# A change to a kernel

A Trainium2 kernel in Tile for eight cores. Each change is traced through the code before it is run; then its result is given, and at the end why.

## The inputs

From the reference program:

~~~python
D_MODEL = 2048
BATCH = 1
SEQ = 256
DEPTH = 1
CTX_LEN = 256
GRID_W = 64
Q_BLOCK = 128
ROPE_THETA = 10000.0
EPS = 1e-6
ADA_CHUNKS = 6
A_HEADS = 16
A_KV_HEADS = 4
A_HEAD_DIM = 128
B_HEADS = 8
B_HEAD_DIM = 64
B_V_DIM = 2 * B_HEAD_DIM
A_Q = A_HEADS * A_HEAD_DIM
A_KV = A_KV_HEADS * A_HEAD_DIM
B_QK = B_HEADS * 2 * B_HEAD_DIM
B_V = B_HEADS * B_V_DIM
KV_WIDTH = 2 * A_KV + B_QK + B_V
IN_WIDTH = KV_WIDTH + A_Q + B_QK + 2 * D_MODEL
D_FF = -(-8 * D_MODEL // (3 * 256)) * 256
kernel_name = "hybrid_gqa_diffattn_prefix_dit_block"
_drawn_inputs = setup_float32
def setup_float32(seed: int = 0) -> dict:
    key = jax.random.key(0)
    ks = jax.random.split(key, 24)
    f32 = jnp.float32
    L = DEPTH
    def w(k, shape, fan_in, s=1.0):
        return jax.random.normal(k, shape, f32) * (s * fan_in ** -0.5)
    def gain(k, shape):
        return 1.0 + 0.05 * jax.random.normal(k, shape, f32)
    return {
        'x': jax.random.normal(ks[0], (BATCH, SEQ, D_MODEL), f32),
        'c': jax.random.normal(ks[1], (BATCH, D_MODEL), f32),
        'ctx': jax.random.normal(ks[2], (BATCH, CTX_LEN, D_MODEL), f32),
        'c_ctx': jax.random.normal(ks[3], (D_MODEL,), f32),
        'w_ada': w(ks[4], (L, D_MODEL, ADA_CHUNKS * D_MODEL), D_MODEL, 0.5),
        'b_ada': 0.02 * jax.random.normal(ks[5], (L, ADA_CHUNKS * D_MODEL), f32),
        'norm1_g': gain(ks[6], (L, D_MODEL)),
        'w_in': w(ks[7], (L, D_MODEL, IN_WIDTH), D_MODEL),
        'q_norm_a': gain(ks[8], (L, A_HEAD_DIM)),
        'k_norm_a': gain(ks[9], (L, A_HEAD_DIM)),
        'q_norm_b': gain(ks[10], (L, B_HEAD_DIM)),
        'k_norm_b': gain(ks[11], (L, B_HEAD_DIM)),
        'lam_q1': 0.1 * jax.random.normal(ks[12], (L, B_HEAD_DIM), f32),
        'lam_k1': 0.1 * jax.random.normal(ks[13], (L, B_HEAD_DIM), f32),
        'lam_q2': 0.1 * jax.random.normal(ks[14], (L, B_HEAD_DIM), f32),
        'lam_k2': 0.1 * jax.random.normal(ks[15], (L, B_HEAD_DIM), f32),
        'subln_g': gain(ks[16], (L, B_V_DIM)),
        'w_br_a': w(ks[17], (L, A_Q, D_MODEL), A_Q),
        'w_br_b': w(ks[18], (L, B_V, D_MODEL), B_V),
        'w_out': w(ks[19], (L, D_MODEL, D_MODEL), D_MODEL),
        'norm2_g': gain(ks[20], (L, D_MODEL)),
        'w_ff_gate': w(ks[21], (L, D_MODEL, D_FF), D_MODEL),
        'w_ff_up': w(ks[22], (L, D_MODEL, D_FF), D_MODEL),
        'w_ff_down': w(ks[23], (L, D_FF, D_MODEL), D_FF),
    }
def setup_float32(seed=0):
    import zlib
    import numpy as np
    out = dict(_drawn_inputs(seed))
    spreads = {}
    factors = {'norm1_g': 8.0,
     'q_norm_a': 8.0,
     'k_norm_a': 8.0,
     'q_norm_b': 8.0,
     'k_norm_b': 8.0,
     'lam_q1': 8.0,
     'lam_k1': 4.166,
     'lam_q2': 64.0,
     'lam_k2': 8.0,
     'subln_g': 7.505,
     'norm2_g': 3.681}
    for name, (base, spread) in spreads.items():
        noise = np.random.default_rng([zlib.crc32(name.encode()), seed]).standard_normal(out[name].shape)
        drawn = base * np.exp(spread * noise) if base else spread * noise
        out[name] = __import__('jax').numpy.asarray(drawn.astype(out[name].dtype))
    for name, factor in factors.items():
        out[name] = (out[name] * factor).astype(out[name].dtype)
    return out
def setup_inputs():
    return {k: jnp.asarray(v).astype(jnp.bfloat16) for k, v in setup_float32(0).items()}
~~~

## The kernel

This version passes the check below. Parts that the changes do not touch are left out, as marked.

~~~python
import math
import numpy as np
import ml_dtypes
import concourse.bass as bass
from concourse import mybir
BF = mybir.dt.bfloat16
F32 = mybir.dt.float32
F16 = mybir.dt.float16
AF = mybir.ActivationFunctionType
ALU = mybir.AluOpType
AX = mybir.AxisListType
C8 = ("core_a", "core_b", "hbm")
EPS = 1e-6
# ... lines 14 to 35 left out
def kernel(tc, ins, outs):
    nc = tc.nc
    V, A, P, T, S = nc.vector, nc.scalar, nc.gpsimd, nc.tensor, nc.sync
    SYNC = mybir.DependencyInfo(mybir.DependencyClass.Sync, mybir.DependencyReason.DATA)
    NOSYNC = mybir.DependencyInfo(mybir.DependencyClass.NoSync, mybir.DependencyReason.DATA)
    hist = []
    def wd(dst, src):
        d = S.dma_start(out=dst, in_=src)
        if len(hist) >= 8:
            tc.add_manual_dep(d.ins, hist[-LIMIT].ins.name, SYNC, reason="bound the loads in flight")
# ... lines 46 to 51 left out
    with tc.sbuf_pool(name="cst", bufs=1) as cst, \
# ... lines 53 to 56 left out
        def bank(name="pb"):
            return psp.tile([128, 512], F32, tag="b", name=name)
        def bankp(name="pp"):
            return ppp.tile([128, 512], F32, tag="p", name=name)
        def bankb(name="pbb"):
# ... lines 62 to 69 left out
        gss = cst.tile([128, 8, 2], F32, name="gss")
        bufA = cst.tile([128, 4112], BF, name="bufA")
        bufO = cst.tile([128, 8, 256], BF, name="bufO")
        bufB = cst.tile([128, 2, 8, 256], BF, name="bufB")
        hbuf = cst.tile([128, 8192], BF, name="hbuf")
        hT = hbuf[:, 0:4096].bitcast(F16).rearrange("p (k n) -> p k n", k=16)
        hcT = hbuf[:, 4096:8192].bitcast(F16).rearrange("p (k n) -> p k n", k=16)
        cg = bufA[:, 0:4096].bitcast(F16).rearrange("p (r k n) -> p r k n", r=8, k=16)
        xg = bufB[:].rearrange("p j r n -> p (j r n)").bitcast(F16).rearrange("p (r k n) -> p r k n", r=8, k=16)
        with tc.collective(replica_groups=GROUPS, shared_outs=[g1[:], gss[:], bufA[:], bufB[:], bufO[:]], sems=16) as cc:
            sem = list(cc.sems)
            def send(dst, src, pat="R p f -> S p R f", form="repeat"):
                s = sem.pop(0)
                inc = cc.remote_dma_broadcast_einops(dst, src, remote_sem=s, **{form: pat})
                return lambda **k: cc.wait_inc(s, inc, acquire=[dst], **k)
            def bcast(*a, block=False, **k):
                send(*a, **k)(block_collective=block)
# ... lines 87 to 90 left out
            tg = tgb[:].rearrange("p (a j n) -> p a j n", a=2, j=2)
            sq2 = cst.tile([128, 2, 256], F32, name="sq2")
# ... lines 93 to 97 left out
            ident = cst.tile([128, 128], BF, name="ident")
            identh = cst.tile([128, 128], F16, name="identh")
            grp = cst.tile([128, 128], F32, name="grp")
            mhalf = cst.tile([128, 16], F32, name="mhalf")
            ones = cst.tile([128, 128], F32, name="ones")
# ... lines 103 to 114 left out
            def warm(n, bk=bankp):
                pw_ = bk("warm")
                for _ in range(n):
                    T.matmul(pw_[:], identh[:], xst[:].rearrange("p i k n -> p (i k n)")[:, 0:512], start=True, stop=True)
# ... lines 119 to 162 left out
            EN = mybir.EngineType
            with tc.manual_schedule(engines={EN.PE, EN.DVE, EN.Activation, EN.Pool, EN.SP}):
# ... lines 165 to 211 left out
                warm(10)
# ... lines 213 to 216 left out
                for d in dB[:4]:
                    tc.add_manual_dep(d.ins, m1_done[-1].ins.name, SYNC, reason="the first exchanges go ahead of the loads")
                wait_x()
                wait_1()
                wait_c = send(cg.rearrange("p r k n -> p r (k n)"), xst[:, 1, :, :].rearrange("p k n -> p (k n)"))
                tc.add_manual_dep(cc.last_trigger.ins, dB[3].ins.name, SYNC, reason="the first loads go ahead of the exchange of ctx")
                V.scalar_tensor_tensor(out=A1[:], in0=g1[:, :, 1, :, :], scalar=1.0,
                                       in1=n1g.rearrange("p (r j) -> p r j", r=8).unsqueeze(3).to_broadcast([128, 8, 2, 2]),
                                       op0=ALU.add, op1=ALU.mult)
                def modulate(hdst, src, cond):
                    for k in range(16):
                        r, j = k // 2, k % 2
                        sca, shi = A1[:, r, j, cond:cond + 1], g1[:, r, 0, j, cond:cond + 1]
                        dst, s_ = hdst[:, k, :].rearrange("p (r n) -> p r n", r=8), src[:, :, k, :]
                        if k % 3 != 2:
                            V.tensor_scalar(out=dst, in0=s_, scalar1=sca, scalar2=shi, op0=ALU.mult, op1=ALU.add)
# ... lines 233 to 240 stand in the diff
                for k in range(0, 16, 4):
                    wd(wgt[ab][:, k:k + 4, :], win[:, k:k + 4, bass.ds(pid * 256 + GT[ab], 256)])
            wd(xo[:], ins["x"][0].rearrange("(t p) c -> p t c", p=128)[:, :, bass.ds(pid * 256, 256)])
            def wload(src, nk, step):
                w = slot()[:, 0:256 * nk].rearrange("p (k c) -> p k c", k=nk)
                for k in range(0, nk, step):
                    wd(w[:, k:k + step, :], src[0].rearrange("(k p) c -> p k c", p=128)[:, k:k + step, :])
                return w
            wbb = wload(ins["w_br_b"], 8, 4)
            wba = wload(ins["w_br_a"], 16, 4)
            for ch in (2, 3, 4):
                wa[ch] = load_ada(ch)
            wot = wload(ins["w_out"], 16, 4)
            qk = cst.tile([128, 2, 5, 128], F16, name="qk")
            kc = cst.tile([128, 2, 2, 128], F16, name="kc")
            vv = cst.tile([128, 4, 2, 128], BF, name="vv")
            kT = cst.tile([128, 2, 512], F16, name="kT")
            qT = cst.tile([128, 4, 256], F16, name="qT")
            P.memset(qT[:, 2:4, :], 0.0)
            oT = cst.tile([128, 3, 256], BF, name="oT")
            def f_tile(n, name):
                return tmp.tile([128, 384], F32, tag="f", bufs=7, name=name)[:, 0:n]
            def sums(parts, n, width, mid=None):
                sj = tmp.tile([128, 384], F32, tag="sj", bufs=2, name="sj")[:, 0:n * width]
                A.activation(sj, parts, AF.Square, scale=width ** -0.5)
                ms = tmp.tile([128, 4], F32, tag="ms", bufs=4, name="ms")
                V.reduce_sum(ms[:, 0:n], sj.rearrange("p (n w) -> p n w", n=n), axis=AX.X)
                V.tensor_scalar(out=ms[:, 0:n], in0=ms[:, 0:n], scalar1=EPS, scalar2=None, op0=ALU.add)
                rr = tmp.tile([128, 4], F32, tag="rr", bufs=6, name="rr")
                if mid is not None:
                    mid()
                P.tensor_tensor(out=rr[:, 0:n], in0=ms[:, 0:n], in1=mhalf[:, 0:n], op=ALU.pow)
                return rr
# ... lines 274 to 286 stand in the diff
                for kv in range(2):
                    pb = bankp("pca")
                    pCA.append(pb)
                    for rt in range(2):
                        for k in range(16):
                            T.matmul(pb[:, 128 * rt:128 * rt + 128], hcT[:, k, 128 * rt:128 * rt + 128],
                                     wA[k][:, 256 + 128 * kv:384 + 128 * kv], start=(k == 0), stop=(k == 15))
                            yield 0.066
                def gate(ab, j, after=None):
                    pg = bankp("pg")
                    for k in range(16):
                        T.matmul(pg[:, 0:256], wgt[ab][:, k, 128 * j:128 * j + 128], hT[:, k, :], start=(k == 0), stop=(k == 15))
                        if k < 15:
                            yield 0.131
                    A.activation(tg[:, ab, j, :], pg[:, 0:256], AF.Tanh, scale=0.5)
                    yield 0.131
                for j in range(2):
                    yield from gate(1, j)
                mvs = [(ch, j, k) for ch in range(2, 5) for j in range(2) for k in range(16)]
                pm = []
                def matvec(n):
                    for _ in range(n):
# ... lines 309 to 311 left out
                        if not pm:
                            pm.append(bankp("pm"))
                        o = 4 * ch + 2 * j
                        T.matmul(pm[0][:, o:o + 2], wa[ch][:, k, 128 * j:128 * j + 128], sc[:, k, :], start=(k == 0), stop=(k == 15))
                for j in range(2):
                    for _ in gate(0, j):
                        matvec(3)
                        yield 0.21
                for ch in range(2, 5):
                    V.tensor_tensor(out=ad[:, ch - 2, :, :], in0=pm[0][:, 4 * ch:4 * ch + 4].rearrange("p (j c) -> p j c", j=2),
# ... lines 322 to 337 stand in the diff
                    for t in range(2):
                        T.transpose(pxo[:, 256 * j + 128 * t:256 * j + 128 * t + 128], xo[:, t, 128 * j:128 * j + 128], ident[:])
                V.tensor_copy(xoT[:].rearrange("p a b -> p (a b)"), pxo[:, 0:512])
                yield 0.131
            G = steps()
            done = [0]
# ... lines 344 to 347 left out
            def fill(us):
                while us > 0:
                    us -= step()
            def fill_to(n):
                while done[0] < n and step() < 9:
                    pass
            class Attn:
                def __init__(self, insts, vidx, bf, bb):
                    self.bf, self.bb = bf, bb
                    self.insts, self.vidx = insts, vidx
                    self.ps, self.nb, self.pr, self.sm, self.rc, self.st = [], [], [], [], {}, {}
                    self.pt, self.po = {}, {}
                def score(self):
                    for qt, inst, rq in self.insts:
                        ps = self.bf("sc")
                        T.matmul(ps[:], qT[:, inst, 128 * qt:128 * qt + 128], kT[:, inst // 2, :], start=True, stop=True)
                        self.ps.append(ps)
                def soft(self, i):
                    rq = self.insts[i][2]
                    nm = tmp.tile([128, 1], F32, tag="nm", bufs=8, name="nm")
                    V.tensor_reduce(out=nm[:], in_=self.ps[i][:], axis=AX.X, op=ALU.max, negate=True)
                    if rq is not None:
                        nb = tmp.tile([128, 1], F32, tag="nb", bufs=8, name="nb")
                        V.tensor_tensor(out=nb[:], in0=nm[:], in1=rq, op=ALU.mult)
                        nm = nb
                    pr = tmp.tile([128, 512], BF, tag="pr", bufs=4, name="pr")
                    sm = tmp.tile([128, 1], F32, tag="sm", bufs=8, name="sm")
                    A.activation(pr[:], self.ps[i][:], AF.Exp, bias=nm[:], scale=1.0 if rq is None else rq, accum_out=sm[:])
                    self.pr.append(pr)
                    self.sm.append(sm)
                def recip(self, i):
                    rc = tmp.tile([128, 1], F32, tag="rc", bufs=8, name="rc")
                    V.reciprocal(rc[:], self.sm[i][:])
                    self.rc[i] = rc
                def trans(self, i):
                    self.pt[i] = self.bb("pT")
                    for m in range(4):
                        T.transpose(self.pt[i][:, m * 128:m * 128 + 128], self.pr[i][:, 128 * m:128 * m + 128], ident[:])
                def copy(self, i, eng):
                    st = tmp.tile([128, 512], BF, tag="st", bufs=4, name="st")
                    (V.tensor_copy if eng is V else A.copy)(st[:], self.pt[i][:, 0:512])
                    self.st[i] = st
                def out(self, i):
                    self.po[i] = self.bf("po")
                    for m in range(4):
                        T.matmul(self.po[i][:, 0:128], self.st[i][:, m * 128:m * 128 + 128], vv[:, m, self.vidx, :], start=(m == 0), stop=(m == 3))
            def attend(B, f, after):
                B.score()
                for i in range(3):
                    B.soft(i)
                fill(f[0])
                B.trans(0)
                B.copy(0, V)
                B.soft(3)
                fill(f[1])
                B.trans(1)
                B.copy(1, V)
                fill(f[2])
                B.trans(2)
                B.copy(2, V)
                B.recip(0)
                B.recip(1)
                B.out(0)
                fill(f[3])
                B.trans(3)
                B.copy(3, A)
                B.out(1)
                after(0)
                fill(f[4])
                B.recip(2)
                B.recip(3)
                B.out(2)
                fill(f[5])
                B.out(3)
                after(1)
            with tc.manual_schedule(engines={EN.PE, EN.DVE, EN.Activation, EN.Pool}):
                pB = [bankp("pb") for _ in range(2)]
                pCB = [bankp("pcb") for _ in range(2)]
                def proj_B(k0, lat):
                    h_, pb, n = (hT, pB, 384) if lat else (hcT, pCB, 256)
                    for k in range(k0, k0 + 4):
                        for rt in range(2):
                            T.matmul(pb[rt][:, 0:n], h_[:, k, 128 * rt:128 * rt + 128], wB[k][:, 0:n], start=(k == 0), stop=(k == 15))
                proj_B(0, 1)
                pgv = [bank("pgv") for _ in range(2)]
                T.matmul(pgv[0][:], onesb[:], gv[:, 0:512], start=True, stop=True)
                T.matmul(pgv[1][:, 0:256], onesb[:], gv[:, 512:768], start=True, stop=True)
                for o, w_, s_ in ((0, 128, 128 ** -0.5), (128, 128, 1.0), (256, 64, 64 ** -0.5), (320, 64, 1.0)):
# ... lines 436 to 441 stand in the diff
                        for i, o in segs:
                            g_ = gq[:, o:o + 2 * half]
                            V.tensor_tensor(out=tb[:, rt, 0, i, :].rearrange("p (h d) -> p h d", h=2), in0=cosv.unsqueeze(1).to_broadcast([128, 2, half]),
                                            in1=g_.rearrange("p (h d) -> p h d", h=2), op=ALU.mult)
                            V.scalar_tensor_tensor(out=tb[:, rt, 1, i, 0:half], in0=sinv, scalar=-1.0, in1=g_[:, half:2 * half], op0=ALU.mult, op1=ALU.mult)
                            V.tensor_tensor(out=tb[:, rt, 1, i, half:2 * half], in0=sinv, in1=g_[:, 0:half], op=ALU.mult)
# ... lines 448 to 451 left out
                V.tensor_tensor(out=lp[:], in0=lv[:, 0:4:2, :], in1=lv[:, 1:4:2, :], op=ALU.mult)
                ls = cst.tile([128, 2], F32, name="ls")
                V.reduce_sum(ls[:], lp[:], axis=AX.X)
                A.activation(ls[:], ls[:], AF.Exp)
                nlam = cst.tile([128, 1], F32, name="nlam")
                V.tensor_tensor(out=nlam[:], in0=ls[:, 1:2], in1=ls[:, 0:1], op=ALU.subtract)
                V.tensor_scalar(out=nlam[:], in0=nlam[:], scalar1=-0.2, scalar2=None, op0=ALU.add)
                tables(TA, 64, 0, ((0, 0), (1, 128)))
                proj_B(4, 1)
                warm(4, bank)
# ... lines 462 to 464 left out
                sjs = [tmp.tile([128, 384], F32, tag="sj", bufs=2, name="sj")[:, 0:256] for _ in range(2)]
# ... lines 466 to 480 left out
                def rows_B(rt):
                    t1 = f_tile(256, "t1").rearrange("p (u s d) -> p u s d", u=2, s=2)
                    t2 = f_tile(256, "t2").rearrange("p (u s d) -> p u s d", u=2, s=2)
                    V.tensor_tensor(out=t1, in0=x4[rt], in1=TB[:, rt, 0, :, :].unsqueeze(2).to_broadcast([128, 2, 2, 64]), op=ALU.mult)
                    for h in range(2):
                        lo, hi = 32 * h, 32 * h + 32
                        so, sh = 32 - 32 * h, 64 - 32 * h
                        V.tensor_tensor(out=t2[:, :, :, lo:hi], in0=x4[rt][:, :, :, so:sh], in1=TB[:, rt, 1, :, lo:hi].unsqueeze(2).to_broadcast([128, 2, 2, 32]), op=ALU.mult)
                    xk = f_tile(128, "xk")
                    V.tensor_tensor(out=xk.rearrange("p (s d) -> p s d", s=2), in0=t1[:, 0, :, :], in1=t2[:, 0, :, :], op=ALU.add)
                    V.tensor_tensor(out=qk[:, rt, 4, :].rearrange("p (s d) -> p s d", s=2), in0=t1[:, 1, :, :], in1=t2[:, 1, :, :], op=ALU.add)
                    xks.append(xk)
                kg = f_tile(256, "kg")
# ... lines 494 to 496 left out
                for rt in range(2):
                    A.copy(vv[:, 2 + rt, 1, :], pB[rt][:, 128:256])
                    A.copy(vv[:, rt, 1, :], pCB[rt][:, 128:256])
                for rt in range(2):
                    V.tensor_tensor(out=kg[:, 128 * rt:128 * rt + 128].rearrange("p (n d) -> p n d", d=64), in0=pCB[rt][:, 0:128].rearrange("p (n d) -> p n d", d=64),
                                    in1=gq[:, 320:384].unsqueeze(1).to_broadcast([128, 2, 64]), op=ALU.mult)
                rms_B(8, 12)
                for s in range(2):
                    A.activation(qk[:, 0, 3, 64 * s:64 * s + 64], xks[0][:, 64 * s:64 * s + 64], AF.Copy, scale=rr[:, s:s + 1])
                V.tensor_tensor(out=kc[:, :, 1, :].rearrange("p r (s d) -> p r s d", s=2), in0=kg.rearrange("p (r s d) -> p r s d", r=2, s=2),
# ... lines 507 to 513 stand in the diff
                for rt in range(2):
                    T.transpose(pk[:, 256 + rt * 128:384 + rt * 128], qk[:, rt, 3, :], identh[:])
                for rt in range(2):
                    T.transpose(pk[:, rt * 128:rt * 128 + 128], kc[:, rt, 1, :], identh[:])
                V.tensor_copy(kT[:, 1, :], pk[:, 0:512])
                A.copy(qT[0:64, 2, :], pk[0:64, 512:768])
                A.copy(qT[64:128, 3, :], pk[64:128, 512:768])
                fill(0.9)
                def rows_A(rt):
                    a3 = pA[rt][:, 0:384].rearrange("p (u d) -> p u d", u=3)
                    if rt:
                        cp = f_tile(384, "cp")
                        A.copy(cp, pA[rt][:, 0:384])
                        a3 = cp.rearrange("p (u d) -> p u d", u=3)
                    t1a = f_tile(384, "t1a").rearrange("p (u d) -> p u d", u=3)
                    t2a = f_tile(384, "t2a").rearrange("p (u d) -> p u d", u=3)
                    V.tensor_tensor(out=t1a[:, 2, :], in0=a3[:, 2, :], in1=TA[:, rt, 0, 1, :], op=ALU.mult)
                    V.tensor_tensor(out=t1a[:, 0:2, :], in0=a3[:, 0:2, :], in1=TA[:, rt, 0, 0:1, :].to_broadcast([128, 2, 128]), op=ALU.mult)
                    for h in range(2):
                        lo, hi = 64 * h, 64 * h + 64
                        so, sh = 64 - 64 * h, 128 - 64 * h
                        V.tensor_tensor(out=t2a[:, 2, lo:hi], in0=a3[:, 2, so:sh], in1=TA[:, rt, 1, 1, lo:hi], op=ALU.mult)
                        V.tensor_tensor(out=t2a[:, 0:2, lo:hi], in0=a3[:, 0:2, so:sh], in1=TA[:, rt, 1, 0:1, lo:hi].to_broadcast([128, 2, 64]), op=ALU.mult)
# ... lines 537 to 551 left out
                def rows_A3(rt, x3, rr):
                    for u in range(3):
                        A.activation(qk[:, rt, u, :], x3[:, u, :], AF.Copy, scale=rr[:, u:u + 1])
                B = Attn([(qt, 2 + s, rr[:, 8 + 2 * qt + s:9 + 2 * qt + s]) for qt in range(2) for s in range(2)], 1, bankp, bankbp)
                def diff(g):
                    V_o = [B.po[2 * g][:, 0:128], B.po[2 * g + 1][:, 0:128]]
                    nl = tmp.tile([128, 1], F32, tag="nl", name="nl")
                    V.tensor_tensor(out=nl[:], in0=B.rc[2 * g + 1][:], in1=nlam[:], op=ALU.mult)
                    o0 = tmp.tile([128, 128], F32, tag="o0", name="o0")
                    A.activation(o0[:], V_o[0], AF.Copy, scale=B.rc[2 * g][:])
                    o1 = tmp.tile([128, 128], F32, tag="o1", name="o1")
                    V.scalar_tensor_tensor(out=o1[:], in0=V_o[1], scalar=nl[:], in1=o0[:], op0=ALU.mult, op1=ALU.add)
                    so = tmp.tile([128, 1], F32, tag="so", name="so")
                    oj = tmp.tile([128, 128], F32, tag="oj", name="oj")
                    A.activation(oj[:], o1[:], AF.Square, scale=128 ** -0.5, accum_out=so[:])
                    return o1, so
                def diff_r(o1, so):
                    V.tensor_scalar(out=so[:], in0=so[:], scalar1=EPS, scalar2=None, op0=ALU.add)
                    ro = tmp.tile([128, 1], F32, tag="ro", name="ro")
                    P.tensor_tensor(out=ro[:], in0=so[:], in1=mhalf[:, 0:1], op=ALU.pow)
                    return o1, ro
                def diff_out(o1, ro):
                    ob = tmp.tile([128, 128], BF, tag="ob", name="ob")
                    V.scalar_tensor_tensor(out=ob[:], in0=o1[:], scalar=ro[:], in1=sg[:], op0=ALU.mult, op1=ALU.mult)
                    return ob
# ... lines 577 to 583 stand in the diff
                        ds.append(rows_A2(0, *a0))
                        ds.append(diff_r(*ds[1]))
                    else:
                        ds.append(diff(1))
                attend(B, (1.2, 0.5, 0.5, 0.5, 0.5, 0.5), after_B)
                d1 = diff_r(*ds[4])
                ob0 = diff_out(*ds[3])
                fill_to(32)
# ... lines 592 to 595 left out
                fill_to(64)
                kg = f_tile(256, "kg")
                sj = tmp.tile([128, 384], F32, tag="sj", bufs=2, name="sj")
                ms = tmp.tile([128, 4], F32, tag="ms", bufs=4, name="ms")
                for rt in range(2):
                    A.activation(sj[:, 0:128], pCA[0][:, 128 * rt:128 * rt + 128], AF.Square, scale=128 ** -0.5, accum_out=ms[:, rt:rt + 1])
                a1 = rows_A2(1, *a1)
                V.tensor_scalar(out=ms[:, 0:2], in0=ms[:, 0:2], scalar1=EPS, scalar2=None, op0=ALU.add)
                rr = tmp.tile([128, 4], F32, tag="rr", bufs=6, name="rr")
                P.tensor_tensor(out=rr[:, 0:2], in0=ms[:, 0:2], in1=mhalf[:, 0:2], op=ALU.pow)
                V.tensor_tensor(out=kg.rearrange("p (n d) -> p n d", d=128), in0=pCA[0][:, 0:256].rearrange("p (n d) -> p n d", d=128),
                                in1=gq[:, 128:256].unsqueeze(1).to_broadcast([128, 2, 128]), op=ALU.mult)
                rows_A3(1, *a1)
                fill_to(64 + 32)
                fill(1.0)
                pob = bankb("pob")
                T.transpose(pob[:, 0:128], ob0[:], ident[:])
                T.transpose(pob[:, 128:256], ob1[:], ident[:])
                A.copy(oT[:, 2, :], pob[:, 0:256])
                wait_o = send(bufO[:], oT[:, 2, :])
                pka = bankh("pka")
                for u in range(3):
                    o = (512, 768, 256)[u]
                    T.transpose(pka[:, o:o + 128], qk[:, 0, u, :], identh[:])
                fill(1.2)
                for u in range(3):
                    o = (640, 896, 384)[u]
                    T.transpose(pka[:, o:o + 128], qk[:, 1, u, :], identh[:])
                V.tensor_tensor(out=kc[:, :, 0, :], in0=kg.rearrange("p (r d) -> p r d", r=2),
                                in1=rr[:, 0:2].unsqueeze(2).to_broadcast([128, 2, 128]), op=ALU.mult)
                A.copy(qT[:, 0:2, :].rearrange("p a b -> p (a b)"), pka[:, 512:1024])
                fill(0.9)
                for rt in range(2):
                    T.transpose(pka[:, rt * 128:rt * 128 + 128], kc[:, rt, 0, :], identh[:])
                V.tensor_copy(kT[:, 0, :], pka[:, 0:512])
# ... lines 631 to 695 stand in the diff
                    T.matmul(prs[:, 128 * t:128 * t + 128], ones[:], drs[:, t, :], start=True, stop=True)
                rBc.append(V.tensor_copy(rB[:], prs[:, 0:256]))
            fg = ins["w_ff_gate"][0].rearrange("(k p) c -> p k c", p=128)
            fu = ins["w_ff_up"][0].rearrange("(k p) c -> p k c", p=128)
            wg0, wg1 = {}, {}
            for k0 in range(0, 16, 4):
                w = slot()[:, 0:3072].rearrange("p (k g c) -> p k g c", k=4, g=2)
# ... lines 703 to 709 left out
            for k0 in range(0, 16, 6):
                n = min(6, 16 - k0)
                w = slot()[:, 0:640 * n].rearrange("p (k g c) -> p k g c", k=n, g=2)
                for a in range(0, n, 2):
                    for gu, f_ in enumerate((fg, fu)):
                        wd(w[:, a:a + 2, gu, :], f_[:, k0 + a:k0 + a + 2, 384:704])
                last_cols.append((k0, n, w))
# ... lines 717 to 734 stand in the diff
                    n = 128 if f < 5 else 64
                    pgt = pb[0][0:n]
                    pup = pb[1] if f < 5 else pb[0][64:128]
                    rb = rB[:] if f < 5 else rB[64:128]
                    bs = tmp.tile([128, 2], F32, tag="bs", bufs=4, name="bs")
                    for i, b_ in enumerate((pgt, pup)):
                        c_ = V.tensor_copy(bs[0:n, i:i + 1], b_[:, 256:257])
                        tc.add_manual_dep(c_.ins, rBc[0].ins.name, NOSYNC, reason="the row scales come first")
                    bg, bu = bs[0:n, 0:1], bs[0:n, 1:2]
                    ta = f_tile(256, "ta")
                    tu = f_tile(256, "tu")
                    V.tensor_tensor(out=ta[0:n], in0=pgt[:, 0:256], in1=rB[0:n], op=ALU.mult)
                    V.tensor_tensor(out=tu[0:n], in0=pup[:, 0:256], in1=rb, op=ALU.mult)
                    sl = f_tile(256, "sl")
                    A.activation(sl[0:n], ta[0:n], AF.Silu, bias=bg)
# ... lines 750 to 760 stand in the diff
                else:
                    c_ = A.copy(wl[:, k0:k0 + n, :, :], w[:, :, :, 256:320])
                tc.add_manual_dep(c_.ins, evs[-1].ins.name, NOSYNC, reason="the earlier columns come first")
            for f in (3, 4, 5):
                ff_ev(ff_mm((f,)))
            wa[5] = load_ada(5)
            ada_mv(wa[5], 5, [ad[:, 3, j, :] for j in range(2)])
            gB = cst.tile([128, 256], F32, name="gB")
            xnat = cst.tile([128, 2, 256], BF, name="xnat")
            pgB = bank("pgB")
            for j in range(2):
                dgt = tmp.tile([128, 128], F32, tag="o0", name="dgt")
                V.tensor_scalar(out=dgt[:], in0=identf[:], scalar1=ad[:, 3, j, 0:1], scalar2=None, op0=ALU.mult)
                T.matmul(pgB[:, 128 * j:128 * j + 128], ones[:], dgt[:], start=True, stop=True)
            V.tensor_copy(gB[:], pgB[:, 0:256])
# ... lines 776 to 782 stand in the diff
                w = slot()[:, 0:4096].rearrange("p (k c) -> p k c", k=2)
                for kk in range(2):
                    k = 2 * g + kk
                    for h in range(2):
                        cs_ = slice(1024 * h, 1024 * h + 1024)
                        if k < 5:
                            wd(w[:, kk, cs_], ins["w_ff_down"][0, 128 * k:128 * k + 128, cs_])
                        else:
                            wd(w[0:64, kk, cs_], ins["w_ff_down"][0, 640:704, cs_])
                            wd(w[64:128, kk, cs_], ins["w_ff_down"][0, 576:640, cs_])
                wdn.append(w)
            pT = hbuf[:, 4096:8192].rearrange("p (t s n) -> p t s n", t=2, s=8)
            fin = cst.tile([128, 2, 256], BF, name="fin")
            bo = bufA[:, 0:4096].rearrange("p (t r b) -> p t r b", t=2, r=8)
            for t in range(2):
                for c in range(4):
                    pd = (bank if c % 2 else bankp)("pd")
                    for k in range(6):
                        T.matmul(pd[:], act[:, k, 128 * t:128 * t + 128], wdn[k // 2][:, k % 2, 512 * c:512 * c + 512], start=(k == 0), stop=(k == 5))
                    o = pT[:, t, 2 * c:2 * c + 2, :].rearrange("p s n -> p (s n)")
                    V.tensor_copy(o[:, 0:256], pd[:, 0:256])
                    A.copy(o[:, 256:512], pd[:, 256:512])
                bcast(bufB[:, t, :, :], pT[:, t, :, :], pat="R p S f -> S p R f", form="rearrange")
# ... lines 806 to 813 left out
            for t in range(2):
                d = S.dma_start(out=outs[0][0, 128 * t:128 * t + 128, :].rearrange("p (r b) -> p r b", r=8), in_=bo[:, t, :, :])
                if t == 0:
                    tc.add_manual_dep(d.ins, cc.last_trigger.ins.name, NOSYNC, reason="the last exchange goes first")
~~~

## The check

Each version is built for the chip and then run in the instruction-level simulator with its race detector on. The run must end, and the outputs must be finite and agree with the reference within bounds. A version can fail by a data race, a semaphore race, a deadlock, NaN or inf, wrong values, a read of memory that it has not written, or a refusal by the build. The simulator fills memory that was never written with NaN and refuses most reads of bytes that still belong to an earlier tile. Tile gives a tile its slot at its first write; tiles of one tag take their slots in the order in which the code first writes them, while other ready work may be reordered; a deadlock over slots is found when the kernel is built.

## Change 1, to the kernel above

~~~diff
--- before.py
+++ after.py
@@ -233,8 +233,6 @@
                         else:
                             A.activation(dst, s_, AF.Identity, bias=shi, scale=sca)
                 modulate(hT, xg, 0)
-                wait_c()
-                modulate(hcT, cg, 1)
             load_wi(SEGA, wA, 512, ((0, 8), (8, 8)), 4)
             wgt = [slot()[:, 0:4096].rearrange("p (k c) -> p k c", k=16) for _ in range(2)]
             for ab in (1, 0):
@@ -274,13 +272,13 @@
             ad = cst.tile([128, 4, 2, 2], F32, name="ad")
             gm = cst.tile([128, 2], F32, name="gm")
             A2 = cst.tile([128, 2], F32, name="A2")
-            xso = cst.tile([128, 2, 257], BF, name="xso")
+            xso = [cst.tile([128, 2, 128 + t], BF, name=f"xso{t}") for t in range(2)]
             xoT = cst.tile([128, 2, 256], BF, name="xoT")
             pA, pCA, pbb, mbs = [], [], [], []
             def steps():
                 for rt in range(2):
                     pA.append(bank("pa"))
-                for rt, ks in ((0, range(0, 12)), (1, range(0, 4)), (0, range(12, 16)), (1, range(4, 16))):
+                for rt, ks in ((0, range(0, 8)), (1, range(0, 8)), (0, range(8, 16)), (1, range(8, 16))):
                     for k in ks:
                         T.matmul(pA[rt][:], hT[:, k, 128 * rt:128 * rt + 128], wA[k][:, 0:512], start=(k == 0), stop=(k == 15))
                         yield 0.263
@@ -322,16 +320,18 @@
                                     in1=svT[:, 50 + ch:57 + ch:6].unsqueeze(2).to_broadcast([128, 2, 2]), op=ALU.add)
                 V.tensor_scalar(out=gm[:], in0=ad[:, 0, :, 0], scalar1=0.5, scalar2=None, op0=ALU.mult)
                 V.scalar_tensor_tensor(out=A2[:], in0=ad[:, 2, :, 0], scalar=1.0, in1=svT[:, 48:50], op0=ALU.add, op1=ALU.mult)
-                V.tensor_copy(xso[:, :, 256], ad[:, 1, :, 0])
+                V.tensor_copy(xso[1][:, :, 128], ad[:, 1, :, 0])
                 for _ in range(2):
                     pbb.append(bankp("pbb"))
-                for j in range(2):
-                    for r in range(8):
-                        T.matmul(pbb[j][:, 0:256], wbb[:, r, 128 * j:128 * j + 128], bufO[:, r, :], start=(r == 0), stop=(r == 7))
-                        yield 0.131
-                for j in range(2):
+                for t in range(2):
+                    for j in range(2):
+                        for r in range(8):
+                            T.matmul(pbb[t][:, 128 * j:128 * j + 128], wbb[:, r, 128 * j:128 * j + 128], bufO[:, r, 128 * t:128 * t + 128], start=(r == 0), stop=(r == 7))
+                            yield 0.066
+                for t in range(2):
                     mb = f_tile(256, "mb")
-                    V.scalar_tensor_tensor(out=mb[:], in0=tg[:, 1, j, :], scalar=1.0, in1=pbb[j][:, 0:256], op0=ALU.add, op1=ALU.mult)
+                    V.scalar_tensor_tensor(out=mb.rearrange("p (j n) -> p j n", j=2), in0=tg[:, 1, :, 128 * t:128 * t + 128], scalar=1.0,
+                                           in1=pbb[t][:, 0:256].rearrange("p (j n) -> p j n", j=2), op0=ALU.add, op1=ALU.mult)
                     mbs.append(mb)
                 pxo = bankb("pxo")
                 for j in range(2):
@@ -436,6 +436,8 @@
                     V.tensor_scalar(out=gq[:, o:o + w_], in0=pgv[0][:, o:o + w_], scalar1=s_, scalar2=None, op0=ALU.mult)
                 A.activation(sg[:], pgv[0][:, 384:512], AF.Copy, scale=0.8)
                 TB = cst.tile([128, 2, 2, 2, 64], F32, name="TB")
+                wait_c()
+                modulate(hcT, cg, 1)
                 def tables(tb, half, base, segs):
                     for rt in range(2):
                         cosv, sinv = rope[:, rt, base:base + half], rope[:, rt, base + half:base + 2 * half]
@@ -507,7 +509,7 @@
                                 in1=rr[:, 4:8].rearrange("p (r s) -> p r s", r=2).unsqueeze(3).to_broadcast([128, 2, 2, 64]), op=ALU.mult)
                 V.tensor_tensor(out=qk[:, 1, 3, :].rearrange("p (s d) -> p s d", s=2), in0=xks[1].rearrange("p (s d) -> p s d", s=2),
                                 in1=rr[:, 2:4].unsqueeze(2).to_broadcast([128, 2, 64]), op=ALU.mult)
-                fill(5.4)
+                fill(4.6)
                 pk = bankh("pkb")
                 for rt in range(2):
                     T.transpose(pk[:, 512 + rt * 128:640 + rt * 128], qk[:, rt, 4, :], identh[:])
@@ -577,7 +579,7 @@
                 ds = []
                 def after_B(g):
                     if g == 0:
-                        fill_to(20)
+                        fill_to(24)
                         ds.append(rows_A(0))
                         ds.append(diff(0))
                         a0 = rows_A1(0, *ds[0])
@@ -631,65 +633,108 @@
                 A.copy(vv[:, 0:2, 0, :], pCA[1][:, 0:256].rearrange("p (r d) -> p r d", r=2))
                 fill(0.6)
                 wait_o(block_collective=True)
-                B = Attn([(qt, hd, None) for hd in range(2) for qt in range(2)], 0, bank, bankb)
-                def heads(hd):
+                B = Attn([(qt, hd, None) for qt in range(2) for hd in range(2)], 0, bank, bankb)
+                def heads(qt):
                     poa = bankb("poa")
                     oas = []
-                    for qt in range(2):
+                    for hd in range(2):
                         oa = tmp.tile([128, 128], BF, tag="oa", bufs=4, name="oa")
-                        V.tensor_scalar(out=oa[:], in0=B.po[2 * hd + qt][:, 0:128], scalar1=B.rc[2 * hd + qt][:], scalar2=None, op0=ALU.mult)
+                        if hd == 0:
+                            V.tensor_scalar(out=oa[:], in0=B.po[2 * qt + hd][:, 0:128], scalar1=B.rc[2 * qt + hd][:], scalar2=None, op0=ALU.mult)
+                        else:
+                            A.activation(oa[:], B.po[2 * qt + hd][:, 0:128], AF.Copy, scale=B.rc[2 * qt + hd][:])
                         oas.append(oa)
-                    fill(0.7)
-                    for qt in range(2):
-                        T.transpose(poa[:, 128 * qt:128 * qt + 128], oas[qt][:], ident[:])
-                    V.tensor_copy(oT[:, hd, :], poa[:, 0:256])
-                    bcast(bufA[:, 2048 * hd:2048 * hd + 2048].rearrange("p (r b) -> p r b", r=8), oT[:, hd, :])
-                attend(B, (1.2, 0.6, 0.6, 0.6, 0.6, 0.6), heads)
+                    fill(0.3)
+                    for hd in range(2):
+                        T.transpose(poa[:, 128 * hd:128 * hd + 128], oas[hd][:], ident[:])
+                    V.tensor_copy(oT[:, qt, :], poa[:, 0:256])
+                    bcast(bufA[:, 2048 * qt:2048 * qt + 2048].rearrange("p (r b) -> p r b", r=8), oT[:, qt, :])
+                B.score()
+                for i in range(3):
+                    B.soft(i)
+                fill(0.8)
+                B.trans(0)
+                B.copy(0, V)
+                fill(0.4)
+                B.trans(1)
+                B.copy(1, V)
+                B.soft(3)
+                B.recip(0)
+                B.recip(1)
+                B.out(0)
+                fill(0.3)
+                B.out(1)
+                fill(0.2)
+                B.trans(2)
+                heads(0)
+                B.copy(2, V)
+                fill(0.3)
+                B.trans(3)
+                B.copy(3, A)
+                B.recip(2)
+                B.recip(3)
+                B.out(2)
+                fill(0.5)
+                B.out(3)
+                heads(1)
                 fill_to(10000)
-                mg = cst.tile([128, 2, 256], BF, name="mg")
-                pba = [bank("pba") for _ in range(2)]
-                bA = bufA[:, 0:4096].rearrange("p (a r b) -> p a r b", a=2, r=8)
-                for hd in range(2):
+                mg = cst.tile([128, 2, 2, 128], BF, name="mg")
+                xn_ = cst.tile([128, 2, 2, 128], BF, name="xnew")
+                bA = bufA[:, 0:4096].rearrange("p (t r h n) -> p t r h n", t=2, r=8, h=2)
+                bB = bufB[:].rearrange("p t r (j n) -> p t r j n", j=2)
+                bx = [bufA[:, 0:2048].rearrange("p (r j c) -> p r j c", r=8, j=2), bufA[:, 2048:4112].rearrange("p (r j c) -> p r j c", r=8, j=2)]
+                def merge(t):
+                    pba = bank("pba")
                     for j in range(2):
                         for r in range(8):
-                            T.matmul(pba[j][:, 0:256], wba[:, 2 * r + hd, 128 * j:128 * j + 128], bA[:, hd, r, :], start=(hd == 0 and r == 0), stop=(hd == 1 and r == 7))
-                        if hd == 1:
-                            ma = f_tile(256, "ma")
-                            V.scalar_tensor_tensor(out=ma[:], in0=tg[:, 0, j, :], scalar=1.0, in1=pba[j][:, 0:256], op0=ALU.add, op1=ALU.mult)
-                            V.tensor_tensor(out=mg[:, j, :], in0=ma[:], in1=mbs[j][:], op=ALU.add)
-                            bcast(bufB[:, j, :, :], mg[:, j, :])
-                warm(8)
-            xn_ = cst.tile([128, 2, 256], BF, name="xnew")
-            pw = [bank("pw") for _ in range(2)]
-            bx = bufA[:].rearrange("p (j r b) -> p j r b", j=2, r=8)
-            for jj in range(2):
-                for j in range(2):
-                    for r in range(8):
-                        T.matmul(pw[j][:, 0:256], wot[:, 2 * r + jj, 128 * j:128 * j + 128], bufB[:, jj, r, :], start=(jj == 0 and r == 0), stop=(jj == 1 and r == 7))
-                    if jj == 1:
-                        V.scalar_tensor_tensor(out=xn_[:, j, :], in0=pw[j][:, 0:256], scalar=gm[:, j:j + 1], in1=xoT[:, j, :], op0=ALU.mult, op1=ALU.add)
-                        V.tensor_scalar(out=xso[:, j, 0:256], in0=xn_[:, j, :], scalar1=A2[:, j:j + 1], scalar2=None, op0=ALU.mult)
-                        bcast(bx[:, j, :, :], xso[:, j, :])
-                        sent5 = cc.last_trigger
-                        lastx = A.activation(sq2[:, j, :], xn_[:, j, :], AF.Square, scale=2048 ** -0.5)
-            pss = bank("pss")
-            for t in range(2):
-                for j in range(2):
-                    T.matmul(pss[:, t:t + 1], sq2[:, j, 128 * t:128 * t + 128], ones[:, 0:1], start=(j == 0), stop=(j == 1))
-            ssl = cst.tile([128, 2], F32, name="ssl")
-            V.tensor_copy(ssl[:], pss[:, 0:2])
-            bcast(gss[:], ssl[:])
-            ss2 = cst.tile([128, 2], F32, name="ss2")
-            V.reduce_sum(ss2[:], gss[:].rearrange("p r t -> p t r"), axis=AX.X)
-            V.tensor_scalar(out=ss2[:], in0=ss2[:], scalar1=EPS, scalar2=None, op0=ALU.add)
-            rs2 = cst.tile([128, 2], F32, name="rs2")
-            P.tensor_tensor(out=rs2[:], in0=ss2[:], in1=mhalf[:, 0:2], op=ALU.pow)
+                            for hd in range(2):
+                                T.matmul(pba[:, 128 * j:128 * j + 128], wba[:, 2 * r + hd, 128 * j:128 * j + 128], bA[:, t, r, hd, :],
+                                         start=(r == 0 and hd == 0), stop=(r == 7 and hd == 1))
+                    ma = f_tile(256, "ma")
+                    V.scalar_tensor_tensor(out=ma.rearrange("p (j n) -> p j n", j=2), in0=tg[:, 0, :, 128 * t:128 * t + 128], scalar=1.0,
+                                           in1=pba[:, 0:256].rearrange("p (j n) -> p j n", j=2), op0=ALU.add, op1=ALU.mult)
+                    V.tensor_tensor(out=mg[:, t, :, :].rearrange("p j n -> p (j n)"), in0=ma, in1=mbs[t], op=ALU.add)
+                    bcast(bufB[:, t, :, :], mg[:, t, :, :].rearrange("p j n -> p (j n)"))
+                sent5 = []
+                def out_proj(t):
+                    pw = bankp("pw")
+                    for j in range(2):
+                        for jj in range(2):
+                            for r in range(8):
+                                T.matmul(pw[:, 128 * j:128 * j + 128], wot[:, 2 * r + jj, 128 * j:128 * j + 128], bB[:, t, r, jj, :],
+                                         start=(jj == 0 and r == 0), stop=(jj == 1 and r == 7))
+                    xs = xso[t]
+                    for j in range(2):
+                        V.scalar_tensor_tensor(out=xn_[:, t, j, :], in0=pw[:, 128 * j:128 * j + 128], scalar=gm[:, j:j + 1], in1=xoT[:, j, 128 * t:128 * t + 128],
+                                               op0=ALU.mult, op1=ALU.add)
+                        A.activation(xs[:, j, 0:128], xn_[:, t, j, :], AF.Copy, scale=A2[:, j:j + 1])
+                    bcast(bx[t].rearrange("p r j c -> p r (j c)"), xs[:].rearrange("p j c -> p (j c)"))
+                    sent5.append(cc.last_trigger)
+                    A.activation(sq2[:, :, 128 * t:128 * t + 128], xn_[:, t, :, :], AF.Square, scale=2048 ** -0.5)
+                merge(0)
+                merge(1)
+                out_proj(0)
+                out_proj(1)
             identf = cst.tile([128, 128], F32, name="identf")
             P.tensor_copy(identf[:], ident[:])
             drs = cst.tile([128, 2, 128], F32, name="drs")
             rB = cst.tile([128, 256], F32, name="rB")
             rBc = []
-            def make_rB():
+            def row_sums():
+                pss = bank("pss")
+                for t in range(2):
+                    for j in range(2):
+                        T.matmul(pss[:, t:t + 1], sq2[:, j, 128 * t:128 * t + 128], ones[:, 0:1], start=(j == 0), stop=(j == 1))
+                ssl = cst.tile([128, 2], F32, name="ssl")
+                V.tensor_copy(ssl[:], pss[:, 0:2])
+                bcast(gss[:], ssl[:])
+                ss2 = cst.tile([128, 2], F32, name="ss2")
+                V.reduce_sum(ss2[:], gss[:].rearrange("p r t -> p t r"), axis=AX.X)
+                V.tensor_scalar(out=ss2[:], in0=ss2[:], scalar1=EPS, scalar2=None, op0=ALU.add)
+                rs2 = cst.tile([128, 2], F32, name="rs2")
+                P.tensor_tensor(out=rs2[:], in0=ss2[:], in1=mhalf[:, 0:2], op=ALU.pow)
+                return rs2
+            def make_rB(rs2):
                 prs = bank("prs")
                 for t in range(2):
                     V.tensor_scalar(out=drs[:, t, :], in0=identf[:], scalar1=rs2[:, t:t + 1], scalar2=None, op0=ALU.mult)
@@ -717,18 +762,18 @@
                 for k in range(n):
                     wg1[k0 + k] = w[:, k, :, :]
             for d in hist[n0:n0 + 4]:
-                tc.add_manual_dep(d.ins, sent5.ins.name, SYNC, reason="the exchange of the rows goes ahead of the loads")
+                tc.add_manual_dep(d.ins, sent5[0].ins.name, SYNC, reason="the exchange of the rows goes ahead of the loads")
             V.memset(act[64:128, 5, :], 0.0)
-            korder = [2 * r for r in range(8)] + [2 * r + 1 for r in range(8)]
-            def ff_mm(fts):
+            def ff_mm(fts, mid=None):
                 pg = {f: [(bank if f in (2, 5) else bankp)("pgu") for _ in range(2 if f < 5 else 1)] for f in fts}
-                for half in range(2):
+                for t in range(2):
                     for f in fts:
                         for gu, pb in enumerate(pg[f]):
-                            for i in range(8):
-                                k = korder[half * 8 + i]
+                            for k in range(16):
                                 lh = wg0[k][:, gu, 128 * f:128 * f + 128] if f < 3 else wg1[k][:, gu, 128 * f - 384:128 * f - 256] if f < 5 else wl[:, k, :, :].rearrange("p a b -> p (a b)")
-                                T.matmul(pb[:, 0:257], lh, bx[:, half, i, :], start=(half == 0 and i == 0), stop=(half == 1 and i == 7))
+                                T.matmul(pb[:, 128 * t:256 + t - 128 * (1 - t)], lh, bx[t][:, k // 2, k % 2, :], start=(k == 0), stop=(k == 15))
+                    if t == 0 and mid is not None:
+                        mid()
                 return pg
             def ff_ev(pg):
                 for f, pb in pg.items():
@@ -750,11 +795,11 @@
                     ev = V.scalar_tensor_tensor(out=act[0:n, f, :], in0=tu[0:n], scalar=bu, in1=sl[0:n], op0=ALU.add, op1=ALU.mult)
                     evs.append(ev)
             evs = []
-            pg = ff_mm((0, 1))
-            pg2 = ff_mm((2,))
-            make_rB()
+            rs2 = []
+            with tc.manual_schedule(engines={EN.PE}):
+                pg = ff_mm((0, 1, 2), mid=lambda: rs2.append(row_sums()))
+                make_rB(rs2[0])
             ff_ev(pg)
-            ff_ev(pg2)
             for i, (k0, n, w) in enumerate(last_cols):
                 if i % 2:
                     c_ = V.tensor_copy(wl[:, k0:k0 + n, :, :], w[:, :, :, 256:320])
@@ -776,7 +821,7 @@
             pxn = bankb("pxn")
             for t in range(2):
                 for j in range(2):
-                    T.transpose(pxn[:, 256 * t + 128 * j:256 * t + 128 * j + 128], xn_[:, j, 128 * t:128 * t + 128], ident[:])
+                    T.transpose(pxn[:, 256 * t + 128 * j:256 * t + 128 * j + 128], xn_[:, t, j, :], ident[:])
             V.tensor_copy(xnat[:].rearrange("p a b -> p (a b)"), pxn[:, 0:512])
             wdn = []
             for g in range(3):
~~~

### Trace

1. The diff, hunk by hunk.
- 233: `wait_c()` and `modulate(hcT, cg, 1)` leave the first scheduled block (bufA as `cg`, hbuf's upper half).
- 274: `xso` becomes two tiles, [128,2,128] and [128,2,129]; the order of the `pA` chunks changes.
- 322: `xso[1][:, :, 128]`; `pbb` and `mb` go by row half t instead of j.
- 436: the ctx wait and modulate arrive after `TB`.
- 507 and 577: `fill(4.6)`, `fill_to(24)`.
- 631: attention A goes qt-major with its own order; `heads(qt)`, `merge(t)`, `out_proj(t)`, `row_sums`; tags "b", "p", "f"; bufA, bufB, gss.
- 717 and 750: `ff_mm` by t with `mid`; a schedule over PE only; `sent5` is a list.
- 776: index of `xn_`.

2. Moved ctx modulate. Does anything read hcT before it is written? `proj_B(0, 1)` and `proj_B(4, 1)` take hT; ctx needs `lat` 0. Lines 462 to 464 and 466 to 480 are left out but stand after the new place. `modulate` uses V and A, both in the second block's engine set. The trigger waits for `dB[3]`, a load already queued, and nothing of the second block. No cycle.

3. Later reading of `cg` against remote writes into bufA. `heads(0)` on core X writes peers' bufA[0:2048]. X runs `wait_o(block_collective=True)` first. A peer sends bufO from `oT[:, 2, :]`, made of `ob0` and `ob1`, which come from attention over `kT[:, 1, :]`. Its ctx columns come from `kc`, so from pCB after k = 15, so from all sixteen hcT slices. Each slice is one finished read of `cg`. The chain orders the write after the last read. Closed.

4. `pA` order: rt0 k0-7, rt1 k0-7, rt0 k8-15, rt1 k8-15. The two groups lie in separate banks, so the `start` of one cannot clear the other's bits. pA[0] ends at step 24, and `fill_to(24)` precedes `rows_A(0)`; pA[1] ends at 32, and `fill_to(32)` still stands. Closed.

5. Does the shorter fill change the "p" slots harmfully? From the printed fills, 4.6 gives 18 steps, 0.9 gives 4, then 5, 2, 2, 5: 36 before `out(1)`. Step 33 opens pCA[0], after po0 and before pT3. Live at po1: po0, pCA[0], pT3 (copied out before) and po1, four at most. The pool size is left out, but pB and pCB hold four "p" tiles at once, so at least four exist. `diff(0)` then releases po0 and po1 before po2. Closed.

6. `pbb[t]`: columns 128j, group j = 0 ends (r = 7) before j = 1 starts. The Trainium skill's PSUM page says a starting matmul clears bits and leaves data, so j = 0's finished sums stay. Sources: `bufO[:, r, 128t:]` with `wbb[:, r, 128j:]`; result columns j n. `mb` reads `tg[:, 1, :, 128t:128t+128]` as [128,2,128] against the same shape, with one PSUM input. mbs[0] and mbs[1] stay in "f" until `merge`, two of seven slots, as many as before.

7. Attention A. insts: (0,0),(0,1),(1,0),(1,1), index 2qt+hd, matching `B.po[2 * qt + hd]` and `rc`. Could the new order cycle over slots? If "b" has four slots and the transposes share them: sc0-3 fill them; pT0 takes sc0's after soft(0); pT1, po0, po1, pT2, poa, pT3, po2 and po3 each take whichever slot is free, and at each of these first writes at most two earlier tiles have a use later in the code. Each release stands earlier in code than the write needing it. The tile `poa` is requested before its write but after pT2's write. `soft(3)` precedes `trans(3)`, and recip 0, 1 precede `heads(0)`. pr, st and oa have four slots for four tiles.

8. Do the fills reach pbb or pxo inside this attention? After step 96, the fills 1.0, 1.2, 0.9, 0.6 give about 30 steps of gate 1's 32. The new fills total 3.1, against 32 gate 0 steps of 0.21 (6.7). So pbb and pxo wait for `fill_to(10000)`, after both heads and after `wait_o`.

9. `oa` for hd = 1 is `A.activation(..., AF.Copy, scale=rc)`: PSUM input, bf16 SBUF output, [128,1] scale, legal on ScalarE. V and A read different banks, po[2qt] and po[2qt+1].

10. Layouts. `oT[:, qt, :]` holds (hd, n), sent to bufA[2048qt:]; `bA` is (t r h n), so `bA[:, t, r, hd, :]` meets `wba[:, 2 * r + hd]`. `mg[:, t]` holds (j, n); `bB[:, t, r, jj, :]` meets `wot[:, 2 * r + jj]`. `xso[t]` holds (j, c): bx[0] = 8·2·128 = 2048, bx[1] = 8·2·129 = 2064, total 4112, bufA's width. `bx[t][:, k // 2, k % 2, :]` gives channel block k in natural order.

11. bx[0] overlays bA[0]: may X's rows land while a peer still runs `merge(0)`? X's `out_proj(0)` needs bufB[:, 0] from all eight cores, each sent from mg[0] after that core's merge(0) matmuls. The later `merge(1)` reads bufA[2048:4096] only. bx[1] likewise follows all merge(1)s. bufB's `xg` was read before hT, on which each sender's attention and bufA exchange rest. The final pT into bufB follows the feed-forward, which needs bx[1] from cores that finished `out_proj(1)`. All three closed.

12. Semaphores: each `send` pops one; two heads, two merges, two row exchanges and gss, as before, so no exhaustion and no sharing.

13. `xso[1][:, :, 128]` is written by V in `steps`, columns 0:128 by A; both precede the broadcast. sq2 is written for both j and each t before pss. `xn_[:, t, j, :]` matches the transposes' 256t+128j.

14. `ff_mm`: t = 0 gives columns 0:128, t = 1 gives 128:257 (256+1-0), widths 128 and 129. Each bank ends t = 0 at k = 15 before t = 1 starts; data stay by the rule of step 6. Column 256 holds the shift product that `bs` copies.

15. PE order there: f0, f1 take four "p", f2 two "b", then pss and prs, four "b". The pw tiles are released by V without needing later PE work, as are pba and pxo. pss waits for sq2, written without any feed-forward result. prs waits for gss, sent from pss. `make_rB` fills rBc before `ff_ev` uses `rBc[0]`. No cycle.

16. `sent5[0]` is the trigger of out_proj(0); the loads tied to it feed only the feed-forward, so no cycle. `lastx`, `korder` and `pg2` vanish; no printed line uses them, and the left-out ranges cannot be judged. identf, drs and rB stand before their use.

17. Forecast. No fault is met on the printed lines. The riskiest new access is the remote write of bx[0] over bA[0], closed by `out_proj(0)` reading `bB[:, t, r, jj, :]` from every core. The left-out pool sizes and lines are what remains uncertain. The version should pass.

Verdict before the run: it passes the check (chance of passing: 83 in 100).

### Result

The version passed the check.

## Why change 1 passed

A near version deadlocked:

~~~text
concourse.bass_interp.DeadlockException: Deadlock detected!
Tile xso_392 (needed by I-1316, InstActivation from kernel.py::710) is waiting for a slot of tag 'xso' (without tag= or offset=, a tile's tag is its name) of pool 'cst' (bufs=1); all of that tag's slots are held by xso_393.
If the tiles on a line above must be live at the same time, raise bufs= for their tag or give some of them another tag.
Core 0, ins I-1318, InstActivation from kernel.py::710 deadlocked waiting for instruction I-1316, InstActivation from kernel.py::710 to start in instruction I-1318
[cut]
~~~

From that version to this one:

~~~diff
--- before.py
+++ after.py
@@ -273,5 +273,5 @@
             gm = cst.tile([128, 2], F32, name="gm")
             A2 = cst.tile([128, 2], F32, name="A2")
-            xso = [cst.tile([128, 2, 128 + t], BF, name="xso") for t in range(2)]
+            xso = [cst.tile([128, 2, 128 + t], BF, name=f"xso{t}") for t in range(2)]
             xoT = cst.tile([128, 2, 256], BF, name="xoT")
             pA, pCA, pbb, mbs = [], [], [], []
~~~

The easiest place to break was the pair `xso`, now two tiles in the one-slot pool `cst`. The near version gave both `name="xso"`. Its message states the rule: without `tag=` or `offset=` a tile's tag is its name, and that tag had one slot, held by xso_393.

The first write goes to the second tile: `V.tensor_copy(xso[1][:, :, 128], ad[:, 1, :, 0])` stands in `steps()`, ahead of `out_proj(0)`. So xso_393 is likely `xso[1]`, and the waiting xso_392 `xso[0]`, first written by the activation `A.activation(xs[:, j, 0:128], ...)` in `out_proj(0)`. `xso[1]` cannot be released before its broadcast in `out_proj(1)`, whose activation likely queues behind the blocked one. `name=f"xso{t}"` gives each half its own tag and slot, so neither waits for the other.

The other main risk is the row exchange landing in bufA over `bA[:, 0]`. Before sending bx[0], `out_proj(0)` reads `bB[:, t, r, jj, :]` from all eight cores, and each sends that only after its own `merge(0)` matmuls. bufA's earlier use as `cg` ends before bufO is sent, and `wait_o(block_collective=True)` holds later sends until every core's bufO has arrived.

On a chip. No chip run of this version is shown, and a pass in the simulator leaves that open.

The trace in hindsight. No single step decided it. Steps 3 and 11 close the remote overwrites soundly, but step 13 checks only the written columns of `xso[1]` and passes over the tag by name in a one-slot pool, the place the near version shows to be decisive. Step 1 notes only that "`xso` becomes two tiles", with their shapes.

Step 8 is true: the fills inside attention A stop short of `pbb` and `pxo`, and `fill_to(10000)` stands in the code after both heads and after `wait_o`. The arithmetic there, 32 steps of 0.21 making 6.7 against 3.1, holds.

Steps 5 and 7 reason over pool sizes that are left out, and step 7 assumes four "b" slots shared with the transposes. The pass settles that no slot cycle arises.

To carry over. To carry over: when one tile is split into several in a `bufs=1` pool, check that each that must be live together has its own tag (its name, without `tag=` or `offset=`) or that `bufs=` is raised for their tag, and compare the order of first writes with the order of last uses.
